# A change to a kernel

A Trainium2 kernel in raw Bass. Each change is traced through the code before it is run; then its result is given, and at the end why.

## The inputs

From the reference program:

~~~python
D_MODEL = 1024
BATCH = 1
SEQ = 256
DEPTH = 1
DEC_BATCH = 8
DEC_SEQ = 4
PAST_LEN = 2048
PAGE_SIZE = 128
N_META = 16
D_CONV = D_MODEL
CONV_W = 31
DN_HEADS = 8
DN_DK = 128
DN_DV = 128
DN_QK = DN_HEADS * DN_DK
DN_V = DN_HEADS * DN_DV
DN_QKV = 2 * DN_QK + DN_V
SHORT_W = 4
CHUNK = 64
O_GLU = 0
O_Q = O_GLU + 2 * D_CONV
O_K = O_Q + DN_QK
O_V = O_K + DN_QK
O_Z = O_V + DN_V
O_A = O_Z + DN_V
O_B = O_A + DN_HEADS
O_GATE = O_B + DN_HEADS
IN_COLS = O_GATE + 2 * D_MODEL
N_EXPERTS = 32
TOP_K = 4
D_FF = D_MODEL
SWIGLU_LIMIT = 7.0
SWIGLU_ALPHA = 1.702
MOE_BLOCK = 128
EPS = 1e-6
kernel_name = 'hybrid_conformer_gdn_moe_step'
_drawn_inputs = setup_inputs
def setup_inputs(seed: int = 0) -> dict:
    key = jax.random.key(seed)
    ks = jax.random.split(key, 32)
    f32 = jnp.float32
    nrm = lambda k, shape, s: jax.random.normal(k, shape, f32) * s
    dt = jnp.exp(jax.random.uniform(ks[12], (DEPTH, DN_HEADS), f32, np.log(1e-3), np.log(1e-1)))
    return {
        'x_prompt': nrm(ks[0], (BATCH, SEQ, D_MODEL), 1.0),
        'x_sample': nrm(ks[1], (DEC_BATCH, DEC_SEQ, D_MODEL), 1.0),
        'state_conf_conv': nrm(ks[2], (DEPTH, DEC_BATCH, CONV_W - 1, D_CONV), 0.5),
        'state_dn_conv': nrm(ks[3], (DEPTH, DEC_BATCH, SHORT_W - 1, DN_QKV), 1.0),
        'state_dn_S': nrm(ks[4], (DEPTH, DEC_BATCH, DN_HEADS, DN_DK, DN_DV), 0.5),
        'meta_tokens': nrm(ks[5], (N_META, D_MODEL), 1.0),
        'norm_mix': 1.0 + nrm(ks[6], (DEPTH, D_MODEL), 0.02),
        'w_in': nrm(ks[7], (DEPTH, D_MODEL, IN_COLS), D_MODEL ** -0.5),
        'w_conf_dw': nrm(ks[8], (DEPTH, CONV_W, D_CONV), CONV_W ** -0.5),
        'b_conf_dw': nrm(ks[9], (DEPTH, D_CONV), 0.02),
        'ln_conf_g': 1.0 + nrm(ks[10], (DEPTH, D_CONV), 0.02),
        'ln_conf_b': nrm(ks[11], (DEPTH, D_CONV), 0.02),
        'w_conf_out': nrm(ks[13], (DEPTH, D_CONV, D_MODEL), D_CONV ** -0.5),
        'b_conf_out': nrm(ks[14], (DEPTH, D_MODEL), 0.02),
        'w_dn_conv': nrm(ks[15], (DEPTH, SHORT_W, DN_QKV), SHORT_W ** -0.5),
        'dn_a_log': jnp.log(jax.random.uniform(ks[16], (DEPTH, DN_HEADS), f32, 1.0, 16.0)),
        'dn_dt_bias': dt + jnp.log(-jnp.expm1(-dt)),
        'dn_norm_w': 1.0 + nrm(ks[17], (DEPTH, DN_DV), 0.02),
        'w_dn_out': nrm(ks[18], (DEPTH, DN_V, D_MODEL), DN_V ** -0.5),
        'w_out': nrm(ks[19], (DEPTH, D_MODEL, D_MODEL), D_MODEL ** -0.5),
        'norm_ffn': 1.0 + nrm(ks[20], (DEPTH, D_MODEL), 0.02),
        'w_router': nrm(ks[21], (DEPTH, D_MODEL, N_EXPERTS), D_MODEL ** -0.5),
        'b_router': nrm(ks[22], (DEPTH, N_EXPERTS), 0.01),
        'w_up': nrm(ks[23], (DEPTH, N_EXPERTS, D_MODEL, 2 * D_FF), D_MODEL ** -0.5),
        'b_up': nrm(ks[24], (DEPTH, N_EXPERTS, 2 * D_FF), 0.02),
        'w_down': nrm(ks[25], (DEPTH, N_EXPERTS, D_FF, D_MODEL), D_FF ** -0.5),
        'b_down': nrm(ks[26], (DEPTH, N_EXPERTS, D_MODEL), 0.02),
        'norm_final': 1.0 + nrm(ks[27], (D_MODEL,), 0.02),
    }
def setup_inputs(seed=0):
    import zlib
    import numpy as np
    out = dict(_drawn_inputs(seed))
    spreads = {}
    factors = {'b_up': 5.39, 'b_down': 6.266, 'norm_final': 3.094}
    for name, (base, spread) in spreads.items():
        noise = np.random.default_rng([zlib.crc32(name.encode()), seed]).standard_normal(out[name].shape)
        drawn = base * np.exp(spread * noise) if base else spread * noise
        out[name] = __import__('jax').numpy.asarray(drawn.astype(out[name].dtype))
    for name, factor in factors.items():
        out[name] = (out[name] * factor).astype(out[name].dtype)
    return out
~~~

## The kernel

This version passes the check below. Parts that the changes do not touch are left out, as marked.

~~~python
import concourse.bass as bass
from concourse import mybir
from contextlib import ExitStack
import math
F32 = mybir.dt.float32
I32 = mybir.dt.int32
U32 = mybir.dt.uint32
ALU = mybir.AluOpType
ACT = mybir.ActivationFunctionType
AX = mybir.AxisListType
P = 128
D = 1024
KC = D // P
META = 16
SEQ = 256
NB, NS = 8, 4
PT = META + SEQ
T = PT + NB * NS
# ... lines 19 to 21 left out
SW = 4
SH = SW - 1
UW = CH + PT + NB * (CH + NS)
QW = SH + PT + NB * (SH + NS)
NE = 32
TOPK = 4
SL = 32
G = P // SL
W = D // G
XB = ((T - META) * TOPK - NE) // SL
# ... lines 32 to 34 left out
NMORE = -(-(T - META) // SL) - 1
# ... lines 36 to 48 left out
R_DW, R_NMIX, R_BDW, R_LNG, R_LNB, R_BCO, R_DN = 0, 31, 32, 33, 34, 35, 36
R_NF = R_DN + 3 * SW
NROWS = R_NF + 1
WRING = 4
A_UH = WRING * 2048
A_SQ = A_UH
A_XNT = A_UH + KC * UW
A_PRE = A_XNT + KC * T
A_XN = A_PRE + 8 * QW
A_PROW = A_XN + 3 * D
A_CH = A_PROW + D
A_KN = A_PRE + 8 * QW
A_QO = A_KN + KC * T
# ... lines 62 to 66 left out
ARENA = 24576
def steps(names):
    return {name: i + 1 for i, name in enumerate(names.split())}
PE_STEP = steps("spread sums rows u qk ktr vtr umtr zt1 v1 zt2 v2 zt3 v3 ks vnm sm qs vns os ot")
DVE_STEP = steps("gb sums dt_arg dt uu qk kd x0 x1 x2 x3 vmm s r o scaled out")
ACT_STEP = steps("packed exps dt vb zt1 zt2 zt3 oq vns root")
POOL_STEP = steps("const um kmask qmask0 um0 qmask um1 um2 um3 vm0 vm1")
def first(b):
    return isinstance(b, int) and b == 0
XROWS = [128, 128, 48]
HROWS = [128, 128, T - PT]
TS = slice(META, T)
N2 = T - META
def h_cols(c):
    return slice(META + 128 * c, META + 128 * c + HROWS[c])
def n_cols(c):
    return slice(128 * c, 128 * c + HROWS[c])
def build(nc, a):
    ctx = ExitStack()
    with ctx:
        def sb(name, shape, dt=F32):
            return ctx.enter_context(nc.sbuf_tensor(name, shape, dt))
        def sem(name):
            return ctx.enter_context(nc.semaphore(name))
        y_d = nc.dram_tensor("y_d", (NE * SL + P * XPAD, D), F32, kind="Internal").ap()
        arena = sb("arena", [P, ARENA])
        xrow = sb("xrow", [P, 3, D])
        acc = sb("acc", [P, KC, T])
        qkv = sb("qkv", [P, 24, T])
        zs = sb("zs", [P, H, T])
        gate = sb("gate", [P, 2 * KC, T])
        pcol = sb("pcol", [P, KC, NROWS])
        ident = sb("ident", [P, P])
        ones = sb("ones", [P, P])
# ... lines 101 to 137 left out
        credit = small(2)
        wring = arena[:, 0:WRING * 2048].rearrange("p (s k n) -> p s k n", s=WRING, k=KC)
        uh = arena[:, A_UH:A_XNT].rearrange("p (k n) -> p k n", k=KC)
        xnT = arena[:, A_XNT:A_PRE].rearrange("p (k n) -> p k n", k=KC)
# ... lines 142 to 147 stand in the diff
        dh = arena[:, A_DH:A_DH + 24 * 24].rearrange("p (k n) -> p k n", k=24)
        utail = arena[:, A_DH + 576:A_DH + 576 + KC * 62].rearrange("p (k n) -> p k n", k=KC)
        samp = temps[:, 3072:3072 + KC * NB * NS].rearrange("p (k n t) -> p k n t", k=KC, n=NB)
        qtail = temps[:, 4144:4144 + 24 * 32].rearrange("p (k n) -> p k n", k=24)
        uout = arena[0:62, A_QO + 1024:A_QO + 2048]
        qout = arena[:, A_PACK:A_PACK + 1024].rearrange("p (b n) -> p b n", b=2)
        def unit(n, w=1):
            if n < 5:
                return temps[:, n * 1024:(n + w) * 1024]
            return arena[:, A_UNIT + (n - 5) * 1024:A_UNIT + (n - 5 + w) * 1024]
        def heads(u, R):
            return u[:, 0:H * R].rearrange("p (h n) -> p h n", h=H)
# ... lines 160 to 163 left out
        s0 = arena[:, A_S0:A_S0 + 8192].rearrange("p (h n v) -> p h n v", h=H, n=NB)
        pack_off = [A_PACK]
        def pack(n, parts):
            v = arena[:, pack_off[0]:pack_off[0] + n * parts]
# ... lines 168 to 171 left out
        vmask = [arena[:, A_PACK + 1024 * g:A_PACK + 1024 * (g + 1)].rearrange("p (n v) -> p n v", n=NB) for g in range(2)]
# ... lines 173 to 195 left out
        def o_tok(c):
            return qkv[:, 16:24, h_cols(c)]
        proj = arena[:, A_PROJ:A_PROJ + 8192].rearrange("p (k n) -> p k n", k=KC)
        wout = arena[:, A_UNIT:A_UNIT + 8192].rearrange("p (k n) -> p k n", k=KC)
        sq = arena[:, A_SQ:A_SQ + KC * T].rearrange("p (k n) -> p k n", k=KC)
        mu = temps[:, 1024:1024 + T]
        rsc = temps[:, 1024 + T:1024 + 2 * T]
        sqh = [temps[:, T * i:T * (i + 1)] for i in range(3)]
        norms = [arena[:, o:o + KC * T].rearrange("p (k n) -> p k n", k=KC) for o in (A_UH, A_KN)]
# ... lines 205 to 227 left out
        def moe_q(n):
            v = qflat[:, moe_off[0]:moe_off[0] + n]
            moe_off[0] += n
            assert moe_off[0] <= 24 * T
# ... lines 232 to 240 left out
        ltr = moe_q(N2)
        tbase, selcol = moe_q(NT + 2), moe_q(NT + 1)
        gt = moe_q(N2)
        pgt = [moe_q(N2) for _ in range(LAST)]
# ... lines 245 to 247 left out
        wup = [arena[:, 2048 * k:2048 * (k + 1)] for k in range(KC)]
        wdn = [arena[:, A_PROJ + 1024 * k:A_PROJ + 1024 * (k + 1)] for k in range(KC)]
# ... lines 250 to 255 left out
        bank = [ctx.enter_context(nc.psum_tensor(f"bank{i}", [P, 512], F32)) for i in range(8)]
# ... lines 257 to 259 left out
        names = """y_zeroed x_in par_in small_in hist_in chist_in const_ready pool_chain dve_chain act_chain
            rstd_ready scales_ready job_done job_evac ab_done win_used win_bank_free u_ready
# ... lines 262 to 275 left out
        win_in = [sem(f"win_in{i}") for i in range(WRING)]
# ... lines 277 to 288 left out
        def tok2(v):
            return v[:, PT:T].rearrange("p (n t) -> p n t", n=NB)
        @block.sync
        def _(sp):
            for dst, src in ((xrow[:, 0, :], a["x_prompt"][0, 0:128, :]),
                             (xrow[:, 1, :], a["x_prompt"][0, 128:256, :]),
# ... lines 295 to 309 stand in the diff
                glu_load(pair)
            sp.dma_start(wab[:, :, :], w_in_v[:, :, O_A:O_GATE]).then_inc(s["small_in"], 16)
            sp.dma_start(alog, a["dn_a_log"].to_broadcast((P, H))).then_inc(s["small_in"], 16)
            sp.dma_start(dtb, a["dn_dt_bias"].to_broadcast((P, H))).then_inc(s["small_in"], 16)
# ... lines 314 to 316 left out
            def win_group(it, col0, weights=w_in_v, first_ring=False):
                for j in range(WRING):
                    sp.wait_ge(s["win_used"], 2 * (j // 2) + 6 if first_ring else WRING * it + j - (WRING - 1))
                    sp.dma_start(wring[:, j, :, :], weights[:, :, bass.ds(col0 + 256 * j, 256)]).then_inc(win_in[j], 16)
# ... lines 321 to 323 left out
            with sp.Fori(5, 7) as it:
                win_group(it, it * 1024 + (2 * D - 5 * 1024))
# ... lines 326 to 330 left out
            win_group(7, 4 * D)
            win_group(8, 0, a["w_conf_out"][0].rearrange("(k p) n -> p k n", p=P))
            sp.wait_ge(s["tail_evac"], 4)
            for b, q in ((0, 0), (0, 1), (0, 2), (0, 3), (1, 0), (1, 1)):
                cols = slice(2048 * b + 512 * q, 2048 * b + 512 * (q + 1))
# ... lines 336 to 342 stand in the diff
            sp.wait_ge(s["sn_done"], 4)
            sp.wait_ge(s["packed_pe"], PE_STEP["ot"])
            sp.dma_start(proj[:, :, :], a["w_dn_out"][0].rearrange("(k p) n -> p k n", p=P)).then_inc(s["projd_in"], 16)
# ... lines 346 to 352 left out
            sp.dma_start(nfin, a["norm_final"].rearrange("(a n) -> a n", a=1).to_broadcast((P, D))
# ... lines 354 to 382 left out
            for dst, src in ((a["y_prompt"][0, 0:128, :], xn2[:, 0, :]),
                             (a["y_prompt"][0, 128:256, :], xn2[:, 1, :]),
                             (a["y_sample"].rearrange("n t d -> (n t) d"), xn2[0:32, 2, :])):
                sp.dma_start(dst, src).then_inc(s["out_done"], 16)
            sp.wait_ge(s["out_done"], 48)
        @block.gpsimd
        def _(pool):
            n = [0]
            def then(ins):
                n[0] += 1
                ins.then_inc(s["pool_chain"], 1)
                pool.wait_ge(s["pool_chain"], n[0])
# ... lines 395 to 397 left out
            for v, c in ((ident, 0.0), (ones, 1.0), (causal, 1.0), (lmask, 0.0)):
# ... lines 399 to 401 left out
            nc.gpsimd.iota(iota_t, pattern=[[1, iota_t.shape[1]]], base=0, channel_multiplier=0,
# ... lines 403 to 406 left out
            then(nc.gpsimd.affine_select(out=ident[:], in_=ident[:], compare_op=ALU.not_equal, fill=1.0, base=0,
# ... lines 408 to 416 left out
            nc.gpsimd.tensor_tensor(strict[:], causal[:], ident[:], ALU.subtract)
# ... lines 418 to 420 left out
            pool.dma_start(y_d[NE * SL:NE * SL + P * XPAD, :].rearrange("(p a) n -> p a n", p=P),
                           gate[:, 0:4, :].rearrange("p k n -> p (k n)")[:, 0:D].unsqueeze(1).to_broadcast((P, XPAD, D))
                           ).then_inc(s["y_zeroed"], 16)
            pool.dma_start(a["cs"][0, :, 0:CH - NS, :], a["state_conf_conv"][0, :, NS:CH, :]
                           ).then_inc(s["sampleconf_out"], 16)
            u_samples = uh[:, :, CH + PT:UW].rearrange("p k (n t) -> p k n t", n=NB)
            conf_samples = acc[:, :, PT:T].rearrange("p k (n t) -> p k n t", n=NB)
# ... lines 428 to 434 stand in the diff
            nc.gpsimd.tensor_tensor(conf_samples, conf_samples, per_channel(R_BDW), ALU.add).then_inc(s["samp_chain"], 1)
            with pool.Fori(1, CW) as tap:
                pool.wait_ge(s["samp_chain"], tap * 2)
                nc.gpsimd.tensor_tensor(samp, u_samples[:, :, :, bass.ds(tap, NS)], per_channel(tap + R_DW), ALU.mult
# ... lines 439 to 443 left out
            nc.gpsimd.tensor_scalar(zs[:, :, TS], zs[:, :, TS], dnw, None, ALU.mult).then_inc(s["zs_ready"], 1)
# ... lines 445 to 452 left out
            blocks(same_m, META)
# ... lines 454 to 464 left out
            nc.gpsimd.tensor_copy(spread[:, 0, :].rearrange("p (h t) -> p h t", h=H),
                                  ident[0:48, 32:48].unsqueeze(1).to_broadcast((48, H, META)))
            nc.gpsimd.tensor_copy(spread[:, 1, :].rearrange("p (j t) -> p j t", j=4),
                                  ident[0:48, 0:32].unsqueeze(1).to_broadcast((48, 4, 32)))
# ... lines 469 to 487 left out
            def packed_level(lev):
                parts = slice(0, 3) if lev < 2 else slice(0, 1)
                if lev == 0:
                    pool.wait_ge(s["packed_dve"], DVE_STEP["uu"])
                    pool.wait_ge(s["packed_pe"], PE_STEP["rows"])
# ... lines 493 to 499 left out
            def token_masks(dst, src, n_heads):
                pool.wait_ge(s["packed_act"], ACT_STEP["packed"])
                nc.gpsimd.tensor_tensor(dst, src.rearrange("p (j t) -> p j t", t=32).unsqueeze(2).to_broadcast((P, n_heads, NB, 32)),
# ... lines 503 to 546 left out
            def selected(b):
                if not first(b):
# ... lines 549 to 606 left out
        def _(pe):
            mm = nc.tensor.matmul
            pe.wait_ge(s["const_ready"], 1)
            def turn_many(b, parts):
                for src, col in parts:
# ... lines 612 to 644 stand in the diff
            def win_round(it, steps=range(WRING), cols=slice(0, T)):
                for j in steps:
                    pe.wait_ge(s["win_bank_free"], it * WRING + (j + 1))
                    win_step(it, j, xnT, cols)
            def glu_round(it):
                for j in range(WRING):
# ... lines 651 to 656 stand in the diff
                    if n >= 4:
                        pe.wait_ge(s["l2_root"], n - 3)
                    mm(bank[4 + n % 4][:, 0:T], ones[:], sqh[n % 3], start=True, stop=True).then_inc(s["l2_sum"], 1)
            glu_round(0)
            history_turns()
            glu_round(1)
            with pe.Fori(2, 4) as it:
                win_round(it, cols=TS)
            pe.wait_ge(s["small_in"], 48)
            for c, (rows, cols) in enumerate((((0, 128), h_cols(0)), ((0, 128), h_cols(1)), ((0, 32), h_cols(2)),
                                              ((32, 48), slice(0, META)))):
                for k in range(KC):
                    last = mm(bank[6][rows[0]:rows[1], 16 * min(c, 2):16 * min(c, 2) + 16], xnT[:, k, cols], wab[:, k, :],
                              start=(k == 0), stop=(k == KC - 1), skip_group_check=True)
            last.then_inc(s["ab_done"], 1)
            win_round(4, range(0, 2), TS)
            pe.wait_ge(s["conf_done"], KC)
            pe.wait_ge(s["samp_chain"], 2 * CW)
            for k in range(KC):
                last = mm(bank[4][:, 0:T], ones[:], acc[:, k, :], start=(k == 0), stop=(k == KC - 1))
            last.then_inc(s["sum_done"], 1)
            win_round(4, range(2, WRING), TS)
            pe.wait_ge(s["squared"], 1)
            for k in range(KC):
                last = mm(bank[5][:, 0:T], ones[:], sq[:, k, :], start=(k == 0), stop=(k == KC - 1))
            last.then_inc(s["sum_done"], 1)
            pe.wait_ge(s["ab_ready"], 1)
            for g in range(2):
                for k in range(4 * g, 4 * g + 4):
                    last = nc.tensor.transpose(bank[6 + g][0:62, P * (k % 4):P * (k % 4 + 1)], utail[:, k, :], ident[:])
# ... lines 687 to 690 left out
            for j in range(WRING):
                pe.wait_ge(s["win_bank_free"], 7 * WRING + (j + 1))
                win_step(7, j, xnT)
                l2_sums(j)
            def turn_tails():
                pe.wait_ge(s["win_bank_free"], 34)
                for k in range(24):
                    b, r = divmod(k, 16)
                    q, i = divmod(r, 4)
                    last = mm(bank[5 + b][32 * q:32 * (q + 1), P * i:P * (i + 1)], qtail[:, k, :], ident[:], start=True, stop=True,
# ... lines 701 to 703 left out
            def conf_half(m):
                j, f = divmod(m, 2)
                if f == 0:
                    pe.wait_ge(win_in[j], 8 * 16 + 16)
# ... lines 708 to 712 left out
                for k in range(KC):
                    last = mm(bank[7][:, 0:N2], wring[:, j, k, P * f:P * (f + 1)], acc[:, k, TS],
                              start=(k == 0), stop=(k == KC - 1))
                last.then_inc(s["job_done"], 1)
            def packed(last):
                last.then_inc(s["packed_pe"], 1)
            def packed_spread():
                pe.wait_ge(s["packed_pool"], POOL_STEP["const"])
                pe.wait_ge(s["rates_ready"], 1)
                for i, (w, kind) in enumerate(((0, g_t), (0, lbeta), (1, g_t), (1, lbeta))):
# ... lines 723 to 730 left out
            def packed_rows():
                pe.wait_ge(s["packed_pool"], POOL_STEP["um"])
                pe.wait_ge(s["uq_evac"], 8)
                packed(mm(bank[6][:, 0:384], ones[:], um_p, start=True, stop=True))
            def packed_products():
# ... lines 736 to 744 left out
                for bk, src in ((bank[5], k_p), (bank[6], v_p)):
                    for i in range(3):
                        last = nc.tensor.transpose(bk[:, P * i:P * (i + 1)], src[:, i, :], ident[:])
                    packed(last)
            def packed_turn():
                pe.wait_ge(s["packed_pool"], POOL_STEP["um0"])
                for i in range(3):
                    last = nc.tensor.transpose(bank[7][:, P * i:P * (i + 1)], um_p[:, i, :], ident[:])
# ... lines 753 to 779 left out
            def meta_state():
                pe.wait_ge(s["packed_dve"], DVE_STEP["vmm"])
                for r in range(4):
                    rows = slice(32 * r, 32 * (r + 1))
                    last = mm(meta_bank[r][:, 0:2 * P], kd_p[rows, 0, :], vmeta[rows, :, :], start=True, stop=True)
# ... lines 785 to 801 left out
            def sample_states(r):
                g, half = divmod(r, 2)
# ... lines 804 to 806 left out
                for j in range(4):
                    rows = slice(32 * j, 32 * (j + 1))
# ... lines 809 to 818 left out
            for c in range(2):
# ... lines 820 to 831 left out
                mm(bank[0][:, 8:16], ones[:], g_t[:, c, :], start=True, stop=True).then_inc(s["small_mm"], 1)
# ... lines 833 to 980 left out
            def turn_h(c, ks, bk, ready):
                R = HROWS[c]
# ... lines 983 to 1037 left out
            def turn(src, dst, ready, n, done):
                pe.wait_ge(ready, n)
                for i in range(W // P):
                    last = nc.tensor.transpose(dst[:, P * i:P * (i + 1)], src[:, P * i:P * (i + 1)], ident[:])
                last.then_inc(done, 1)
            def up_bias(b):
                pe.wait_ge(s["sel_ready"], b + 1)
                if not first(b):
# ... lines 1046 to 1064 left out
            def down(b, ks, landed):
                pe.wait_ge(s["actt_ready"], b + 1)
                if not first(b):
# ... lines 1068 to 1076 left out
            def landed_for(b):
                if first(b):
# ... lines 1079 to 1090 left out
            def turn_gates():
                pe.wait_ge(s["mask_ready"], 2)
                for c in range(3):
                    last = nc.tensor.transpose(bank[5][:, n_cols(c)],
                                               gmat[0:HROWS[c], c, :, :].rearrange("p q n -> p (q n)"),
                                               ident[0:HROWS[c], 0:HROWS[c]])
                last.then_inc(s["pgt_done"], 1)
            def turn_choice(i):
# ... lines 1099 to 1103 left out
                for c in range(3):
                    last = nc.tensor.transpose(bank[3][:, n_cols(c)],
                                               pg4[i][0:HROWS[c], c, :, :].rearrange("p q n -> p (q n)"),
                                               ident[0:HROWS[c], 0:HROWS[c]])
                last.then_inc(s["pgt_done"], 1)
            def combine(i, c, y_count, out):
# ... lines 1110 to 1112 left out
                R = HROWS[c]
                if i == 0:
                    for q in range(G):
                        rows = slice(NE * q, NE * (q + 1))
                        mm(out[q][0:R, :], gt[rows, n_cols(c)], bdn[rows, :], start=True, stop=False,
                           skip_group_check=True)
                for q in range(G):
                    rows = slice(SL * q, SL * (q + 1))
                    last = mm(out[q][0:R, :], pgt[i][rows, n_cols(c)], ysb[rows, :],
# ... lines 1122 to 1177 left out
        def _(act):
            fn = nc.scalar.activation
            n = [0]
            def then(ins):
# ... lines 1182 to 1195 stand in the diff
                fn(rstd[0:R, c:c + 1], ss[0:R, c:c + 1], ACT.Sqrt, bias=c_eps[0:R], scale=1.0 / D).then_inc(s["rstd_ready"], 1)
            fn(credit[:, 0:1], c_one, ACT.Copy).then_inc(s["win_bank_free"], 1)
            fn(credit[:, 1:2], c_one, ACT.Copy).then_inc(s["win_bank_free"], 1)
# ... lines 1199 to 1212 stand in the diff
                if it:
                    history_copies()
                for j in range(WRING):
                    act.wait_ge(s["win_used"], it * WRING + (j + 1))
# ... lines 1217 to 1221 left out
                    fn(acc[:, bass.ds(k, 1), :], bg[:, 0:T].unsqueeze(1), ACT.Sigmoid).then_inc(s["win_bank_free"], 1)
# ... lines 1223 to 1225 left out
            def qkv_copies(it, steps=range(WRING)):
                for j in steps:
                    act.wait_ge(s["win_used"], it * WRING + (5 * WRING + j + 1))
                    for f in range(2):
                        src = bank[2 * (j % 2) + f]
                        k = it * 8 + (2 * j + f)
                        fn(pre[:, 2 * j + f, SH:SH + PT], src[:, 0:PT], ACT.Copy)
                        fn(pre[:, 2 * j + f, SH + PT:QW].rearrange("p (n t) -> p n t", n=NB)[:, :, SH:SH + NS],
                           tok2(src), ACT.Copy).then_inc(s["qkv_copied"], 1)
                        fn(qtail[:, bass.ds(k, 1), 0:SH], src[:, PT - SH:PT].unsqueeze(1), ACT.Copy)
                        last = fn(qtail[:, bass.ds(k, 1), SH:SH + NB * SH].rearrange("p a (n t) -> p (a n) t", n=NB),
                                  tok2(src)[:, :, NS - SH:NS], ACT.Copy)
# ... lines 1238 to 1241 left out
            for j in range(WRING):
                act.wait_ge(s["win_used"], 2 * WRING + j + 1)
                for f in range(2):
                    last = fn(zs[:, 2 * j + f, TS], bank[2 * (j % 2) + f][:, 0:N2], ACT.Silu)
                last.then_inc(s["win_bank_free"], 1)
            def gate_round(it, steps=range(WRING)):
                for j in steps:
                    act.wait_ge(s["win_used"], (3 + it) * WRING + j + 1)
                    last = fn(gate[:, it * 8 + 2 * j, TS], bank[2 * (j % 2)][:, 0:N2], ACT.Sigmoid)
                    last = fn(gate[:, it * 8 + 2 * j + 1, TS], bank[2 * (j % 2) + 1][:, 0:N2], ACT.Sigmoid)
# ... lines 1252 to 1267 left out
            then(fn(rsc, bank[5][:, 0:T], ACT.Ln, bias=c_eps, scale=1.0 / D))
            fn(rsc, rsc, ACT.Exp, scale=-0.5).then_inc(s["ln_std"], 1)
            act.wait_ge(s["scaled"], 1)
            for k in range(KC):
                fn(acc[:, k, :], acc[:, k, :], ACT.Silu, bias=pcol[:, k, R_LNB:R_LNB + 1],
                   scale=pcol[:, k, R_LNG:R_LNG + 1]).then_inc(s["conf_act"], 1)
# ... lines 1274 to 1276 left out
            for j in range(WRING):
                qkv_copies(V_ROUND, (j,))
                for i in range(4 * j, 4 * j + 4):
                    act.wait_ge(s["l2_sum"], i + 1)
                    fn(norms[i // 8][:, i % 8, :], bank[4 + i % 4][:, 0:T], ACT.Ln, bias=c_epsq if i < H else c_eps,
# ... lines 1282 to 1287 left out
            def packed_copies():
                act.wait_ge(s["tail_out"], 16 * (NB + 1))
                act.wait_ge(s["l2_scaled"], 16)
                for dst, first_head in ((k_p, H), (v_p, 2 * H)):
                    fn(dst[:, 0, :].rearrange("p (h t) -> p h t", h=H), qkv[:, first_head:first_head + H, 0:META], ACT.Copy)
                for dst, first_head in ((k_p[:, 1:3, :], H), (v_p[:, 1:3, :], 2 * H), (q_p, 0)):
                    last = fn(dst.rearrange("p g (j t) -> p (g j) t", j=4), qkv[:, first_head:first_head + H, h_cols(2)],
                              ACT.Copy)
                packed(last)
            def packed_exps():
                act.wait_ge(s["packed_dve"], DVE_STEP["sums"])
                fn(ex_p, sums_p[:, 0:6], ACT.Exp)
                act.wait_ge(s["packed_pe"], PE_STEP["rows"])
# ... lines 1301 to 1325 left out
            def output_roots(c, src):
                for h in range(H):
                    last = fn(square[:, h, :], src(h), ACT.Square, accum_out=o_ss[:, 8 * c + h:8 * c + h + 1])
# ... lines 1329 to 1388 left out
            def row_root(c, h_count):
                R = HROWS[c]
                act.wait_ge(s["h_ready"], h_count)
                then(fn(xn2[0:R, c, :], xrow[0:R, c, :], ACT.Square, accum_out=ss[0:R, c:c + 1]))
                fn(rstd[0:R, c:c + 1], ss[0:R, c:c + 1], ACT.Sqrt, bias=c_eps[0:R], scale=1.0 / D
                   ).then_inc(s["row_rstd"], 1)
            def scale_rows(i, c):
                act.wait_ge(s["rinv_ready"], i + 1)
                fn(xn2[0:HROWS[c], c, :], xrow[0:HROWS[c], c, :], ACT.Copy, scale=rstd[0:HROWS[c], c:c + 1]
# ... lines 1398 to 1445 left out
            for i in range(LAST):
# ... lines 1447 to 1450 left out
                fn(pgt[i], bank[3][:, 0:N2], ACT.Copy).then_inc(s["pgt_ready"], 1)
# ... lines 1452 to 1457 left out
            for c in range(3):
                R = HROWS[c]
                act.wait_ge(s["comb_added"], G * (3 * (LAST - 1) + c + 1))
                then(fn(xn2[0:R, c, :], xrow[0:R, c, :], ACT.Square, accum_out=ss[0:R, c:c + 1]))
                fn(rstd[0:R, c:c + 1], ss[0:R, c:c + 1], ACT.Sqrt, bias=c_eps[0:R], scale=1.0 / D
                   ).then_inc(s["row_rstd"], 1)
        @block.vector
        def _(dve):
            v = nc.vector
            n = [0]
            def then(ins):
                n[0] += 1
                ins.then_inc(s["dve_chain"], 1)
                dve.wait_ge(s["dve_chain"], n[0])
            stt = v.scalar_tensor_tensor
            for k in range(KC):
                v.memset(uh[:, k, 0:CH], 0.0)
            for k in range(8):
                v.memset(pre[:, k, 0:SH], 0.0)
# ... lines 1477 to 1502 stand in the diff
                n_parts = len(chunks[0]) - 1
                for tap in range(n_taps):
                    for part in range(n_parts):
                        for i, chunk in enumerate(chunks):
                            weight, (out, src) = chunk[0], chunk[1 + part]
                            if tap == 0:
                                last = v.tensor_scalar(out, src(tap), weight(tap), bias[i] if bias else None, ALU.mult,
                                                       *([ALU.add] if bias else []))
                            else:
                                dve.wait_ge(s["conv_chain"], base + (2 * n_parts * (tap - 1) + 2 * part + i + 1))
                                last = stt(out, src(tap), weight(tap), out, ALU.mult, ALU.add)
# ... lines 1514 to 1518 left out
            with dve.Fori(0, KC // 2) as it:
                pair = []
                for i in range(2):
# ... lines 1522 to 1526 left out
                    v.tensor_tensor(us, us, acc[:, bass.ds(k, 1), PT:T].rearrange("p a (n t) -> p (a n) t", n=NB), ALU.mult
                                    ).then_inc(s["u_ready"], 1)
                    src = uh[:, bass.ds(k, 1), :]
                    pair.append((lambda tap, k=k: one(pcol[:, bass.ds(k, 1), R_DW + tap:R_DW + tap + 1]),
                                 (one(acc[:, bass.ds(k, 1), 0:PT]), lambda tap, src=src: one(src[:, :, tap:tap + PT]))))
                dve.wait_ge(s["u_ready"], it * 2 + 2)
                taps(CW, pair, it * CLINKS, s["conf_done"],
                     [one(pcol[:, bass.ds(it * 2 + i, 1), R_BDW:R_BDW + 1]) for i in range(2)])
            dve.wait_ge(s["ab_done"], 1)
            for c in range(3):
                R = XROWS[c]
                last = v.tensor_copy(abt[0:R, c, :], bank[6][0:R, 16 * c:16 * c + 16])
# ... lines 1539 to 1545 left out
            then(v.tensor_scalar(mu, bank[4][:, 0:T], 1.0 / D, None, ALU.mult))
            v.tensor_tensor(acc[:, :, :], acc[:, :, :], mu.unsqueeze(1).to_broadcast((P, KC, T)), ALU.subtract
                            ).then_inc(s["centered"], 1)
            dve.wait_ge(s["ln_std"], 1)
            v.tensor_tensor(acc[:, :, :], acc[:, :, :], rsc.unsqueeze(1).to_broadcast((P, KC, T)), ALU.mult
# ... lines 1551 to 1555 left out
            stt(g_t, g_t, -1.0, alog.unsqueeze(1).to_broadcast((P, 3, H)), ALU.mult, ALU.mult).then_inc(s["rates_ready"], 1)
# ... lines 1557 to 1561 left out
            def short_conv(it, j):
                pair = []
                base = it * (4 * QLINKS) + (QBASE + j // 2 * QLINKS)
                for i in (j, j + 1):
# ... lines 1566 to 1571 left out
                    pair.append((lambda tap, i=i: pcol[:, i, bass.ds(it + (R_DN + 3 * tap), 1)],
                                 (one(dst[:, :, 0:PT]), lambda tap, i=i: pre[:, i, tap:tap + PT]),
                                 (dst[:, :, PT:T].rearrange("p a (n t) -> p (a n) t", n=NB),
                                  lambda tap, hist=hist: hist[:, :, tap:tap + NS])))
                dve.wait_ge(s["conv_chain"], base + 2)
                taps(SW, pair, base + 2, s["conv_ready"])
            def l2_scale(i):
# ... lines 1579 to 1585 stand in the diff
            for j in range(0, 8, 2):
# ... lines 1587 to 1593 stand in the diff
                dve.wait_ge(s["tail_t_done"], 3)
                v.tensor_copy(qout[:, 0, :], bank[5][:, :]).then_inc(s["tail_evac"], 1)
                dve.wait_ge(s["tail_t_done"], 4)
                v.tensor_copy(qout[0:64, 1, :], bank[6][0:64, :]).then_inc(s["tail_evac"], 1)
# ... lines 1598 to 1618 left out
            def packed_decay():
                dve.wait_ge(s["packed_pe"], PE_STEP["rows"])
# ... lines 1621 to 1637 left out
            def packed_start():
                dve.wait_ge(s["packed_pe"], PE_STEP["umtr"])
                eye = ident[:].unsqueeze(1).to_broadcast((P, 3, P))
# ... lines 1641 to 1660 left out
            def sample_residuals():
# ... lines 1662 to 1664 left out
                for g in range(2):
                    last = stt(vb_p[:, 1 + g, :], bank[7][:, P * g:P * (g + 1)], nbe_p[:, 1 + g:2 + g], vb_p[:, 1 + g, :],
# ... lines 1667 to 1676 left out
            def sample_turned():
                dve.wait_ge(s["packed_pe"], PE_STEP["ot"])
                dve.wait_ge(s["zs_ready"], 1)
                v.tensor_tensor(qkv[:, 0:H, h_cols(2)], bank[7][:, 0:2 * P].rearrange("p (h t) -> p h t", h=H),
                                zs[:, :, h_cols(2)], ALU.mult).then_inc(s["o_ready"], 1)
            def add_states(r):
                g, half = divmod(r, 2)
                dve.wait_ge(s["sn_done"], r + 1)
                for j in range(4):
                    for n in range(4 * half, 4 * half + 4):
                        h = 4 * g + j
                        last = stt(s0[:, h, n, :], s0[:, h, n, :], dec_s[:, NB * h + n:NB * h + n + 1],
                                   bank[4 + j][:, P * (n % 4):P * (n % 4 + 1)], ALU.mult, ALU.add)
                last.then_inc(s["s_added"], 1)
            def scale_outputs(c, src):
# ... lines 1692 to 1694 left out
                for g in range(2):
                    last = v.tensor_tensor(o_tok(c)[:, 4 * g:4 * g + 4, :], src(g),
                                           w[:, 4 * g:4 * g + 4].unsqueeze(2).to_broadcast((P, 4, P)), ALU.mult)
                last.then_inc(s["o_scaled"], 1)
            def finish_outputs(c, banks):
                for g in range(2):
                    dve.wait_ge(s["ot_done"], 2 * c + g + 1)
                    v.tensor_tensor(qkv[:, 4 * g:4 * g + 4, h_cols(c)], four(banks[g]), zs[:, 4 * g:4 * g + 4, h_cols(c)],
# ... lines 1703 to 1705 left out
            for c in range(2):
                tt = h_cols(c)
                dt, eg, uu, qk, x, xt, qe, um = (heads(w, P) for w in (u_dt, u_eg, u_u, u_qk, u_x, u_xt, u_qe, u_um))
                kd, vb, vn = (heads(w, P) for w in (u_kd, u_vb, u_kb))
                eye = ident[:].unsqueeze(1)
# ... lines 1711 to 1720 left out
                for g in range(2):
                    dve.wait_ge(s["eg_ready"], 2 * c + g + 1)
                    for h in range(4 * g, 4 * g + 4):
                        last = stt(dt[:, h, :], bank[1 + g][:, P * (h % 4):P * (h % 4 + 1)], gcb[:, h:h + 1], neg[:],
# ... lines 1725 to 1810 left out
            for m in range(KC):
                dve.wait_ge(s["y_mm_done"], m + 1)
                then(v.tensor_tensor(gate[:, KC + m, TS], bank[m % 2][:, 0:N2], gate[:, KC + m, TS], ALU.mult))
                v.tensor_tensor(gate[:, m, TS], gate[:, m, TS], gate[:, KC + m, TS], ALU.add).then_inc(s["y_mm_evac"], 1)
# ... lines 1815 to 1855 left out
            for c in range(3):
                R = HROWS[c]
# ... lines 1858 to 1941 left out
            def activate(b, turned):
# ... lines 1943 to 1951 left out
                stt(hgl, hl, 1.0, hg, ALU.add, ALU.mult).then_inc(s["hid_read"], 1)
# ... lines 1953 to 1970 left out
            v.tensor_copy(gt, bank[5][:, 0:N2]).then_inc(s["mask_ready"], 1)
# ... lines 1972 to 1985 left out
            def add_fetched(c):
                R = HROWS[c]
# ... lines 1988 to 2019 left out
            for c in range(3):
                R = HROWS[c]
# ... lines 2022 to 2041 left out
    for name, shape in _OUTS.items():
# ... lines 2043 to 2046 left out
~~~

## The check

Each version is built for the chip and then run in the instruction-level simulator with its race detector on. The run must end, and the outputs must be finite and agree with the reference within bounds. A version can fail by a data race, a semaphore race, a deadlock, NaN or inf, wrong values, a read of memory that it has not written, or a refusal by the build. The simulator fills memory that was never written with NaN and refuses most reads of bytes that still belong to an earlier tile. The race detector takes semaphore waits and drains, with what follows from them, as order. Queue order serves between TensorE's matmuls and transposes, except in the row-tile case below; on another engine it does not order a compute instruction's write after an earlier compute instruction's read, whatever the distance. It also counts as data races, when nothing orders them, two engines on one PSUM bank and 32-partition quadrant, reads included; two matmuls from different row tiles of one tiling mode into one bank and quadrant; and two Pool instructions in which different Q7 cores both read or both write the same 16 partitions, the cores being counted from each operand's start partition. A wait on an engine's compute instruction covers its earlier compute instructions. Most reads of SBUF or PSUM bytes last written under another tensor's name are refused, padding included.

## Change 1, to the kernel above

~~~diff
--- before.py
+++ after.py
@@ -142,6 +142,9 @@
         pre = arena[:, A_PRE:A_XN].rearrange("p (k n) -> p k n", k=8)
         scales = arena[:, A_XN:A_XN + 3 * P].rearrange("p (c n) -> p c n", c=3)
         squares = arena[:, A_XN + 3 * P:A_XN + 3 * P + 2 * D].rearrange("p (c n) -> p c n", c=2)
+        rs_row = arena[:, A_XN + 3 * P + 2 * D:A_XN + 3 * P + 2 * D + T]
+        nrow = arena[0:KC, A_PROW - 2 * P:A_PROW - P]
+        ncol = arena[:, A_PROW - P:A_PROW - P + KC]
         prow = arena[0:NROWS, A_PROW:A_CH]
         chrow = arena[0:120, A_CH:A_CH + 2 * D].rearrange("p (c n) -> p c n", c=2)
         dhrow = temps[0:24, 0:3072]
@@ -295,15 +298,21 @@
                              (xrow[0:32, 2, :], a["x_sample"].rearrange("n t d -> (n t) d")),
                              (xrow[32:48, 2, :], a["meta_tokens"])):
                 sp.dma_start(dst, src).then_inc(s["x_in"], 16)
+            sp.dma_start(nrow, a["norm_mix"].rearrange("a (k n) -> (a k) n", k=KC)).then_inc(s["x_in"], 16)
             def glu_load(pair):
                 for j, col in enumerate((256 * pair, D + 256 * pair)):
                     slot = 2 * (pair % 2) + j
                     sp.dma_start(wring[:, slot, :, :], w_in_v[:, :, col:col + 256]).then_inc(win_in[slot], 16)
             glu_load(0)
+            for r, src in ((R_DW, a["w_conf_dw"][0]), (R_NMIX, a["norm_mix"]), (R_BDW, a["b_conf_dw"]),
+                           (R_LNG, a["ln_conf_g"]), (R_LNB, a["ln_conf_b"]), (R_BCO, a["b_conf_out"]),
+                           (R_DN, a["w_dn_conv"][0].rearrange("t (a n) -> (t a) n", a=3)),
+                           (R_NF, a["norm_ffn"])):
+                sp.dma_start(prow[r:r + src.shape[0], :], src).then_inc(s["par_in"], 16)
+            glu_load(1)
             for t in range(2):
                 sp.dma_start(chrow[:, t, :], a["state_conf_conv"][0, 4 * t:4 * t + 4].rearrange("n t d -> (n t) d")
                              ).then_inc(s["chist_in"], 16)
-            glu_load(1)
             sp.dma_start(dhrow, a["state_dn_conv"][0].rearrange("n t d -> (n t) d")).then_inc(s["hist_in"], 16)
             for pair in (2, 3):
                 sp.wait_ge(s["win_used"], 2 * (pair - 1))
@@ -336,7 +345,7 @@
                 sp.dma_start(a["dp"][0, 0][:, cols], qout[32 * q:32 * q + SH, b, :]).then_inc(s["qkv_tail_out"], 16)
                 sp.dma_start(a["ds"][0].rearrange("n t d -> (n t) d")[:, cols], qout[32 * q + SH:32 * q + 27, b, :]
                              ).then_inc(s["qkv_tail_out"], 16)
-            sp.wait_ge(s["job_done"], 13 + KC)
+            sp.wait_ge(s["job_done"], 9 + KC)
             for h in range(H):
                 sp.dma_start(s0[:, h, :, :], a["state_dn_S"][0, :, h].rearrange("n k v -> k n v")
                              ).then_inc(s["s0_in"], 16)
@@ -428,7 +437,7 @@
             def per_channel(row):
                 return pcol[:, :, bass.ds(row, 1)].unsqueeze(3).to_broadcast((P, KC, NB, NS))
             pool.wait_ge(s["u_ready"], KC)
-            pool.wait_ge(s["job_evac"], 11)
+            pool.wait_ge(s["job_evac"], 13)
             nc.gpsimd.tensor_tensor(conf_samples, u_samples[:, :, :, 0:NS], per_channel(R_DW), ALU.mult
                                     ).then_inc(s["samp_chain"], 1)
             pool.wait_ge(s["samp_chain"], 1)
@@ -612,33 +621,40 @@
                     k, m = src.shape
                     last = nc.tensor.transpose(b[0:m, col:col + k], src, ident[0:k, 0:k])
                 last.then_inc(s["job_done"], 1)
-            pe.wait_ge(s["par_in"], 128)
-            turn_many(bank[0], [(prow[:, P * k:P * (k + 1)], NROWS * k) for k in range(KC)])
+            pe.wait_ge(s["x_in"], 16 * 5)
+            nc.tensor.transpose(bank[3][:, T:T + KC], nrow, ident[0:KC, 0:KC])
+            for c, (rows, cols) in enumerate((((0, 128), h_cols(0)), ((0, 128), h_cols(1)), ((0, 32), h_cols(2)),
+                                              ((32, 48), slice(0, META)))):
+                rows = slice(*rows)
+                for k in range(KC):
+                    last = mm(bank[k][:, cols], xrow[rows, min(c, 2), P * k:P * (k + 1)], ident[rows, rows],
+                              start=True, stop=True)
+            last.then_inc(s["job_done"], 1)
             for c in range(3):
+                R = XROWS[c]
                 pe.wait_ge(s["scales_ready"], c + 1)
-                R = XROWS[c]
-                for g in range(2):
-                    for k in range(4 * g, 4 * g + 4):
-                        last = mm(bank[1 + 2 * c + g][:, R * (k % 4):R * (k % 4 + 1)], xrow[0:R, c, P * k:P * (k + 1)],
-                                  scales[0:R, c, 0:R], start=True, stop=True)
-                    last.then_inc(s["job_done"], 1)
-            pe.wait_ge(s["job_evac"], 7)
+                last = mm(bank[c][:, T:T + R], ones[0:R, :], scales[0:R, c, 0:R], start=True, stop=True)
+            last.then_inc(s["job_done"], 1)
+            def param_turns():
+                pe.wait_ge(s["par_in"], 128)
+                turn_many(bank[4], [(prow[:, P * k:P * (k + 1)], NROWS * k) for k in range(KC)])
             def history_turns():
                 pe.wait_ge(s["chist_in"], 32)
+                pe.wait_ge(s["job_evac"], KC + 1)
                 for t in range(2):
                     for g in range(2):
                         turn_many(bank[4 + 2 * t + g],
                                   [(chrow[:, t, P * k:P * (k + 1)], 120 * (k % 4)) for k in range(4 * g, 4 * g + 4)])
                 pe.wait_ge(s["hist_in"], 16)
                 for g in range(2):
-                    pe.wait_ge(s["job_evac"], 8 + g)
+                    pe.wait_ge(s["job_evac"], KC + 2 + g)
                     turn_many(bank[4 + g], [(dhrow[:, P * k:P * (k + 1)], 24 * (k % 12)) for k in range(12 * g, 12 * g + 12)])
             def win_step(it, j, rhs, cols=slice(0, T), halves=None):
-                for slot in (halves or ((j, 0),))[::1]:
-                    pe.wait_ge(win_in[slot[0]], it * 16 + 16)
-                halves = halves or ((j, 0), (j, 1))
-                for f, (slot, half) in enumerate(halves):
+                for f, (slot, half) in enumerate(halves or ((j, 0), (j, 1))):
+                    pe.wait_ge(win_in[slot], it * 16 + 16)
                     for k in range(KC):
+                        if first(it) and j == 0 and f == 0:
+                            pe.wait_ge(s["job_evac"], k + 1)
                         last = mm(bank[2 * (j % 2) + f][:, 0:cols.stop - cols.start], wring[:, slot, k, P * half:P * (half + 1)],
                                   rhs[:, k, cols], start=(k == 0), stop=(k == KC - 1))
                 last.then_inc(s["win_used"], 1)
@@ -651,6 +667,8 @@
                     pe.wait_ge(s["win_bank_free"], it * WRING + (j + 1))
                     pair = 2 * (j // 2)
                     win_step(it, j, xnT, halves=((pair, j % 2), (pair + 1, j % 2)))
+                    if it == 0 and j == 0:
+                        param_turns()
             def l2_sums(step):
                 for n in range(4 * step, 4 * step + 4):
                     pe.wait_ge(s["l2_sq"], n + 1)
@@ -1182,14 +1200,9 @@
                 n[0] += 1
                 ins.then_inc(s["act_chain"], 1)
                 act.wait_ge(s["act_chain"], n[0])
-            for r, src in ((R_DW, a["w_conf_dw"][0]), (R_NMIX, a["norm_mix"]), (R_BDW, a["b_conf_dw"]),
-                           (R_LNG, a["ln_conf_g"]), (R_LNB, a["ln_conf_b"]), (R_BCO, a["b_conf_out"]),
-                           (R_DN, a["w_dn_conv"][0].rearrange("t (a n) -> (t a) n", a=3)),
-                           (R_NF, a["norm_ffn"])):
-                act.dma_start(prow[r:r + src.shape[0], :], src).then_inc(s["par_in"], 16)
             act.wait_ge(s["const_ready"], 1)
             fn(wait_scratch, c_one, ACT.Sqrt)
-            act.wait_ge(s["x_in"], 64)
+            act.wait_ge(s["x_in"], 16 * 5)
             for c in range(3):
                 R = XROWS[c]
                 then(fn(squares[0:R, c % 2, :], xrow[0:R, c, :], ACT.Square, accum_out=ss[0:R, c:c + 1]))
@@ -1199,14 +1212,14 @@
             def history_copies():
                 for t in range(2):
                     for g in range(2):
-                        act.wait_ge(s["job_done"], 8 + 2 * t + g)
+                        act.wait_ge(s["job_done"], 4 + 2 * t + g)
                         for k in range(4 * g, 4 * g + 4):
                             last = fn(sample_u(k)[:, 4 * t:4 * t + 4, 0:CH],
                                       bank[4 + 2 * t + g][:, 120 * (k % 4):120 * (k % 4 + 1)].rearrange("p (n t) -> p n t", n=4),
                                       ACT.Copy)
                         last.then_inc(s["job_evac"], 1)
                 for g in range(2):
-                    act.wait_ge(s["job_done"], 12 + g)
+                    act.wait_ge(s["job_done"], 8 + g)
                     fn(dh[:, 12 * g:12 * g + 12, :], bank[4 + g][:, 0:288].rearrange("p (k n) -> p k n", k=12), ACT.Copy
                        ).then_inc(s["job_evac"], 1)
             for it in range(2):
@@ -1477,26 +1490,23 @@
             v.memset(qtail, 0.0)
             then(v.memset(abt, 0.0))
             dve.wait_ge(s["job_done"], 1)
-            v.tensor_copy(pcol[:, :, :], bank[0][:, 0:KC * NROWS].rearrange("p (k n) -> p k n", k=KC)
-                          ).then_inc(s["job_evac"], 1)
-            dve.wait_ge(s["job_evac"], 1)
+            v.tensor_copy(ncol, bank[3][:, T:T + KC])
             for c in range(3):
                 R = XROWS[c]
                 dve.wait_ge(s["rstd_ready"], c + 1)
                 then(v.reciprocal(rstd[0:R, c:c + 1], rstd[0:R, c:c + 1]))
                 v.tensor_scalar(scales[0:R, c, :], ident[0:R, :], rstd[0:R, c:c + 1], None, ALU.mult).then_inc(s["scales_ready"], 1)
-            for c in range(3):
-                for g in range(2):
-                    j = 1 + 2 * c + g
-                    R = XROWS[c]
-                    dve.wait_ge(s["job_done"], j + 1)
-                    src = bank[j][:, 0:4 * R].rearrange("p (k n) -> p k n", k=4)
-                    for rows, cols in (((0, 128), h_cols(c)),) if c < 2 else (((0, 32), h_cols(2)), ((32, 48), slice(0, META))):
-                        n_rows = rows[1] - rows[0]
-                        last = v.tensor_tensor(xnT[:, 4 * g:4 * g + 4, cols], src[:, :, rows[0]:rows[1]],
-                                               pcol[:, 4 * g:4 * g + 4, R_NMIX:R_NMIX + 1].to_broadcast((P, 4, n_rows)),
-                                               ALU.mult)
-                    last.then_inc(s["job_evac"], 1)
+            dve.wait_ge(s["job_done"], 2)
+            for c in range(2):
+                v.tensor_copy(rs_row[:, h_cols(c)], bank[c][:, T:T + XROWS[c]])
+            v.tensor_copy(rs_row[:, h_cols(2)], bank[2][:, T:T + 32])
+            then(v.tensor_copy(rs_row[:, 0:META], bank[2][:, T + 32:T + 48]))
+            for k in range(KC):
+                stt(xnT[:, k, :], bank[k][:, 0:T], ncol[:, k:k + 1], rs_row, ALU.mult, ALU.mult).then_inc(s["job_evac"], 1)
+            dve.wait_ge(s["job_done"], 3)
+            v.tensor_copy(pcol[:, :, :], bank[4][:, 0:KC * NROWS].rearrange("p (k n) -> p k n", k=KC)
+                          ).then_inc(s["job_evac"], 1)
+            dve.wait_ge(s["job_evac"], KC + 1)
             def one(v4):
                 return v4.rearrange("p a n -> p (a n)")
             def taps(n_taps, chunks, base, last_sem, bias=None):
@@ -1579,7 +1589,7 @@
                 dve.wait_ge(s["l2_inv"], 2 - i)
                 w = qkv[:, 8 * i:8 * i + 8, :]
                 v.tensor_tensor(w, w, norms[i], ALU.mult).then_inc(s["l2_scaled"], 8)
-            dve.wait_ge(s["job_evac"], 13)
+            dve.wait_ge(s["job_evac"], 15)
             with dve.Fori(0, 2) as it:
                 for j in range(0, 8, 2):
                     short_conv(it, j)
@@ -1587,7 +1597,7 @@
                 short_conv(V_ROUND, j)
             def conf_evac(*ms):
                 for m in ms:
-                    dve.wait_ge(s["job_done"], 13 + m + 1)
+                    dve.wait_ge(s["job_done"], 9 + m + 1)
                     stt(gate[:, m, TS], bank[7][:, 0:N2], pcol[:, m, R_BCO:R_BCO + 1], gate[:, m, TS],
                         ALU.add, ALU.mult).then_inc(s["conf_mm_evac"], 1)
             def tails_out():
~~~

### Trace

1. Hunks in order, with T = 272 + 32 = 304, KC = 8, NROWS = 49.
- New arena views `rs_row` (304 columns), `nrow` (8 partitions × 128), `ncol` (128 × 8).
- SP: a fifth `x_in` DMA into `nrow`; the eight `prow` loads (`par_in`) move to SP; `glu_load(1)` goes ahead of `chrow`.
- SP: `job_done` wait 13+KC becomes 9+KC.
- Pool: `job_evac` wait 11 becomes 13.
- PE: `nrow` transposed into `bank[3]`; `xrow` turned into `bank[k]` by 32 matmuls; row scales spread into `bank[0..2][:, T:]`; `param_turns` into `bank[4]`; new `job_evac` waits; `win_in` wait per half.
- PE: `param_turns()` called after round 0, step 0.
- ACT: `prow` DMAs removed; `x_in` wait 80.
- ACT: `job_done` waits 4..7 and 8, 9.
- DVE: `ncol`, `rs_row`, `xnT` by `stt`, `pcol` from `bank[4]`.
- DVE: `job_evac` 15; `job_done` 9+m+1.

2. Do the new views overlap? Offsets from A_XN: `scales` 0..384, `squares` 384..2432, `rs_row` 2432..2736. A_PROW = A_XN + 3072, so `nrow` is 2816..2944 and `ncol` 2944..2952. The ranges are disjoint and lie under the one tensor `arena`; nothing grows.

3. Is `x_in` counted in full? Four `xrow` DMAs plus `nrow` give 5 × 16 = 80, and both PE and ACT wait for `16 * 5`. Only the full total meets it. `norm_mix` is (1, 1024), and `(a k) n` with k=8 gives (8, 128), the shape of `nrow`. `par_in` is still 8 × 16 = 128, waited for in `param_turns`.

4. The turn of x on PE, run by hand. The transpose of `nrow` has k = 8 rows from partition 0 and writes `bank[3][:, 304:312]`, 128 partitions. Then:
- c=0: `xrow[0:128, 0, ...]`, `ident[0:128, 0:128]`, output `bank[k][:, 16:144]`.
- c=1: the same rows, output `bank[k][:, 144:272]`.
- c=2: `xrow[0:32, 2, ...]`, `ident[0:32, 0:32]`, output `bank[k][:, 272:304]`, K = 32 from partition 0.
- c=3: `xrow[32:48, 2, ...]`, `ident[32:48, 32:48]`, output `bank[k][:, 0:16]`, K = 16 from partition 32.

Columns 0..304 are each written once, all within 512. Every matmul has `start=True, stop=True`, which clears bits and leaves data, so no sum is lost. In c=3 both operands start at partition 32, a legal tile row.

5. Are the c=2 and c=3 writes ordered? The Trainium skill, "TensorE: Matmul & The Clock Gate", states that the row of a tile is taken from the partition where `lhsT` and `rhs` start, and that K=32 slices at partitions 32i land in distinct row groups and run concurrently. So c=2 uses row tile 0 and c=3 row tile 32, both no more than 32 rows deep and 128 columns wide. For k=0, matmul 17 of the loop (c=2) and matmul 25 (c=3) both write `bank[0]` on all four quadrants; for k=7, matmuls 24 and 32 both write `bank[7]`. Between them stand only other 32-row matmuls. The loop holds no `wait_ge`, and the single `last.then_inc(s["job_done"], 1)` comes after c=3, k=7.

The Trainium skill, "PSUM — Partial Sum Buffer", states that different row tiles may not use one bank at the same time, that software must synchronise them, and that disjoint columns of a bank do not avoid a collision. The check's own rule excludes queue order across row tiles and counts this pair as a race. The removed code took `xrow[0:R, c, ...]` with R = 48 as one matmul from partition 0, so the pair is new. Within one call of `meta_state` or `combine` each row tile has its own bank: `meta_bank[r]`, `out[q]`. This is a data race on all eight banks, on every schedule.

6. `job_done` recount. The x turn gives 1, the scale spread 2, `param_turns` 3, the four `chrow` turns 4..7, the two `dhrow` turns 8, 9. The old total was 1+6+4+2 = 13, the new one 9. ACT's `4 + 2*t + g` runs 4, 5, 6, 7 and `8 + g` runs 8, 9. `conf_evac` waits 10 for m=0 and 17 for m=7, equal to SP's 9+KC. All increments shown come from PE, and the numbers agree.

7. `job_evac` recount: can two engines meet one wait? DVE gives 1..8 (`stt`) and 9 (`pcol`). ACT's first increment follows `job_done` 4, which PE issues only after `wait_ge(job_evac, KC + 1)` = 9. So ACT gives 10..13 and 14, 15 strictly later. The `dhrow` turn g=0 rewrites `bank[4]` after count 10, ACT's copy of `bank[4]`; g=1 rewrites `bank[5]` after 11. Pool's 13 covers `pcol` and the four history copies; DVE's 15 covers `dh`. Each value has one meaning.

8. Scale spread against DVE's bank reads. DVE copies `ncol` from `bank[3]` after `job_done` 1; PE next writes only `bank[0..2][:, 304:304+R]`, ending at 432. These matmuls wait on `scales_ready`, which DVE raises after its `job_done` 1 wait, so they follow the turn of x. The `rs_row` copies wait for `job_done` 2. `bank[2]` columns 304..336 are sample rows, going to `rs_row[272:304]`; 336..352 are meta rows, going to `rs_row[0:16]`, which matches the `xrow` layout. With 16:144 and 144:272 the whole row is written.

9. DVE read-after-write and operands. `ncol` is covered by the `then(v.reciprocal(...))` behind it, and `rs_row` by `then(v.tensor_copy(rs_row[:, 0:META], ...))`. The `stt` has one PSUM tensor input, an SBUF pointer scalar and one SBUF tensor input, all from partition 0, and computes x · norm · rstd. It is legal and gives the old value.

10. Reuse of banks by round 0. At j=0, f=0, matmul k waits `job_evac` k+1: k=0 writes `bank[0]` after the `stt` that read it, and reads `xnT[:, 0]`; k=7 waits for 8. So f=1 (`bank[1]`), `param_turns` (`bank[4]`) and j=1 (`bank[2]`, `bank[3]`) come after all eight `stt`s. `first(it)` is true for the integer 0 of `glu_round(0)`. The removed `job_evac` 7 wait is thereby replaced. The `chrow` turn into `bank[4]` is held by the wait for 9 until `pcol` is copied.

11. Is there a cycle? `param_turns` needs `par_in`, which SP issues with no wait in front. DVE's wait for `job_done` 3 needs PE's step 0, which needs the two ACT credits, `win_in[0..1]` = 16 and counts 1..8, all earlier. The `win_in` wait now sits ahead of each half's own slot. Most of ACT's round body, lines 1217 to 1221, is left out. No cycle appears in the printed lines.

12. Weighing. The counts, the layout and the bank reuse close. A fault remains: the matmuls from `xrow[0:32, 2]` and `xrow[32:48, 2]` write the same bank and quadrants from two row tiles with no semaphore between them. It occurs in PE's first job, ahead of any later stage, and does not depend on timing. The build should accept the operands, and the run is expected to stop on a data race in PSUM, first at `bank[0]`.

Verdict before the run: it fails with a data race (chance of passing: 10 in 100).

### Result

The version failed with a data race.

~~~text
PsumBankConflict: PSUM bank conflict (core 0): PE WRITE(bank0) and the earlier PE WRITE(bank0) both use PSUM bank 0, partitions 0-31, and nothing orders them: the earlier instruction is PE instruction #18 and engine PE is only synchronized with PE instructions through #0. PSUM collision: two Tensor Engine matmuls from different row tiles (stationary operands at SBUF partitions 0 and 32, tiling mode 32x128) write the same PSUM bank quadrant (partitions 0-127 and 0-127) without ordering. The PE array runs different row tiles of one tiling mode concurrently; on trn2 this is NRT error 1004 (PSUM_COLLISION) at 4 or more fp32 columns per matmul and silently wrong sums at 1-2 columns.
Prior Instruction I-935 :  PE Matmult out=[dt.float32@bank0_set+272:[[512, 128], [1, 32]]] in=[dt.float32@ident_set:[[128, 32], [1, 32]], dt.float32@xrow_set+2048:[[3072, 32], [1, 128]]] start_tensor_calc=True stop_tensor_calc=True tile_size=(32, 128) tile_position=(0, 0) 
Current Instruction I-943 :  PE Matmult out=[dt.float32@bank0_set:[[512, 128], [1, 16]]] in=[dt.float32@ident_set+4128:[[128, 16], [1, 16]], dt.float32@xrow_set+100352:[[3072, 16], [1, 128]]] start_tensor_calc=True stop_tensor_calc=True tile_size=(32, 128) tile_position=(32, 0) 
~~~

## Trying a fix

Step 5 found this fault. I-935 is the c=2, k=0 matmul (`ident` and `xrow` rows 0-31, tile position (0, 0)); I-943 is c=3, k=0 (offset 4128 = 32 * 128 + 32, position (32, 0)). Both must use one row tile, so both need operands starting at partition 0.

~~~diff
--- before.py
+++ after.py
@@ -626,7 +626,7 @@
             for c, (rows, cols) in enumerate((((0, 128), h_cols(0)), ((0, 128), h_cols(1)), ((0, 32), h_cols(2)),
                                               ((32, 48), slice(0, META)))):
-                rows = slice(*rows)
+                R, picked = XROWS[min(c, 2)], slice(*rows)
                 for k in range(KC):
-                    last = mm(bank[k][:, cols], xrow[rows, min(c, 2), P * k:P * (k + 1)], ident[rows, rows],
+                    last = mm(bank[k][:, cols], xrow[0:R, min(c, 2), P * k:P * (k + 1)], ident[0:R, picked],
                               start=True, stop=True)
             last.then_inc(s["job_done"], 1)
~~~

Both matmuls now contract all 48 loaded rows from partition 0, and the `ident` columns 0..31 or 32..47 pick the tokens. The other rows add exact zeros. Output columns and `job_done` counts stay, and the `nrow` transpose into `bank[3]` also starts at partition 0. The new mix is a 48-row tile beside 128-row ones in one bank, all at row position 0. The remaining risk is a later fault that the early stop hid, likely in bank or semaphore order; steps 6 to 10 argue against it. Chance of passing: 86 in 100.

The patched version passed the check.

The run confirms that reading `xrow[0:R, ...]` from partition 0 for both pieces clears the conflict; the patched version was not run on a chip. It is a cure: every matmul of the loop now starts at partition 0, so no bank is written from two row positions. "Both must use one row tile" is too strong: a semaphore wait between c=2 and c=3 would also order them, with the `job_done` counts adjusted if it used that semaphore.

## Why change 1 failed

The rule that decides the case stands in the Trainium skill, "PSUM — Partial Sum Buffer": different row tiles may not use one bank at the same time, and software must synchronise them. That page reports error 1004 from 4 fp32 columns per matmul, so a chip is exposed too whenever the two overlap (not run). Before the change, one 48-row matmul from partition 0 turned each block of the third chunk.

The trace in hindsight. Step 5 decided it: it named the c=2 and c=3 matmuls at k=0 into `bank[0]` before the run. One detail of step 11 is false: step 0 of round 0 waits for `win_bank_free` to reach `it * WRING + (j + 1)` = 1, so it needs the first ACT credit only, not both. The finding of no cycle is unaffected. Step 9's "gives the old value" holds only up to rounding, as the `stt` multiplies by the norm weight first and by the row scale second, where the old code did the reverse. The result bears out step 4's reading that the build accepts operands from partition 32. Steps 6, 7 and 11 rested partly on left-out lines (other increments of `job_done` and `job_evac`, ACT's round body); the patched version changes no wait value and passed, which agrees with their findings. The same pair on banks 1 to 7 follows from the loop but was not reported, as the check stopped at `bank0`; the patched line removes it on all eight banks.

To carry over. When a change splits one matmul into pieces whose operands lie in different row tiles of one tiling mode, check that no two of them write the same PSUM bank and 32-partition quadrant without a semaphore wait or an explicit drain between them. Queue order and disjoint columns do not separate row tiles.
